# A change to a kernel

A Trainium2 kernel in raw Bass. Each change is traced through the code before it is run; then its result is given, and at the end why.

## The inputs

From the reference program:

~~~python
D_MODEL = 1024
BATCH = 1
SEQ = 256
DEPTH = 2
N_MIXERS = 2
N_META = 16
RMS_EPS = 1e-6
RET_HEADS = 4
RET_QK_DIM = D_MODEL // RET_HEADS
RET_V_DIM = 2 * D_MODEL // RET_HEADS
RET_CHUNK = 128
ROPE_BASE = 10000.0
LRU_WIDTH = D_MODEL
LRU_BLOCKS = 4
LRU_BLOCK_W = LRU_WIDTH // LRU_BLOCKS
LRU_C = 8.0
LRU_CONV_W = 4
LRU_CONV_LEFT = 2
FFN_HIDDEN = 3 * D_MODEL
FFN_CONV_W = 3
FFN_CONV_LEFT = 1
N_RET = (DEPTH + 1) // 2
N_LRU = DEPTH // 2
kernel_name = "hybrid_retention_rglru_convffn_encoder"
_drawn_inputs = setup_inputs
def setup_inputs(seed: int = 0) -> dict:
    key = jax.random.key(seed)
    ks = jax.random.split(key, 20)
    D, R, F, NB, bw = D_MODEL, LRU_WIDTH, FFN_HIDDEN, LRU_BLOCKS, LRU_BLOCK_W
    nrm = jax.random.normal
    a0 = jax.random.uniform(ks[12], (N_LRU, 2, R), jnp.float32, 0.9, 0.999)
    p = a0 ** (1.0 / LRU_C)
    lam = jnp.log(p) - jnp.log1p(-p)
    return {
        "x": nrm(ks[0], (BATCH, SEQ, D), jnp.float32),
        "meta_tokens": nrm(ks[1], (N_META, D), jnp.float32),
        "norm_gains": 1.0 + 0.05 * nrm(ks[2], (DEPTH, 4, D), jnp.float32),
        "ret_w_in": nrm(ks[3], (N_RET, D, 6 * D), jnp.float32) * D ** -0.5,
        "ret_w_out": nrm(ks[4], (N_RET, 2 * D, D), jnp.float32) * (2 * D) ** -0.5,
        "lru_w_in": nrm(ks[5], (N_LRU, D, 2 * R), jnp.float32) * D ** -0.5,
        "lru_conv_w": nrm(ks[6], (N_LRU, LRU_CONV_W, R), jnp.float32) * LRU_CONV_W ** -0.5,
        "lru_conv_b": 0.01 * nrm(ks[7], (N_LRU, R), jnp.float32),
        "lru_w_a": nrm(ks[8], (N_LRU, 2, NB, bw, bw), jnp.float32) * bw ** -0.5,
        "lru_b_a": 0.01 * nrm(ks[9], (N_LRU, 2, R), jnp.float32),
        "lru_w_i": nrm(ks[10], (N_LRU, 2, NB, bw, bw), jnp.float32) * bw ** -0.5,
        "lru_b_i": 0.01 * nrm(ks[11], (N_LRU, 2, R), jnp.float32),
        "lru_lambda": lam,
        "lru_w_out": nrm(ks[13], (N_LRU, R, D), jnp.float32) * R ** -0.5,
        "ffn_w_in": nrm(ks[14], (DEPTH, D, 2 * F), jnp.float32) * D ** -0.5,
        "ffn_conv_w": nrm(ks[15], (DEPTH, FFN_CONV_W, 2 * F), jnp.float32) * FFN_CONV_W ** -0.5,
        "ffn_conv_b": 0.01 * nrm(ks[16], (DEPTH, 2 * F), jnp.float32),
        "ffn_w_out": nrm(ks[17], (DEPTH, F, D), jnp.float32) * F ** -0.5,
    }
def setup_inputs(seed=0):
    import zlib
    import numpy as np
    out = dict(_drawn_inputs(seed))
    spreads = {}
    factors = {'lru_b_a': 45.412, 'lru_b_i': 27.139, 'ffn_conv_b': 3.056}
    for name, (base, spread) in spreads.items():
        noise = np.random.default_rng([zlib.crc32(name.encode()), seed]).standard_normal(out[name].shape)
        drawn = base * np.exp(spread * noise) if base else spread * noise
        out[name] = __import__('jax').numpy.asarray(drawn.astype(out[name].dtype))
    for name, factor in factors.items():
        out[name] = (out[name] * factor).astype(out[name].dtype)
    return out
~~~

## The kernel

This version passes the check below. Parts that the changes do not touch are left out, as marked.

~~~python
from contextlib import ExitStack
import concourse.bass as bass
from concourse import mybir
import numpy as np
F32 = mybir.dt.float32
F16 = mybir.dt.float16
ALU = mybir.AluOpType
ACTF = mybir.ActivationFunctionType
AX_X = mybir.AxisListType.X
P = 128
BANK = 512
EPS = 1e-6
W_SCALE = 2.0 ** 6
A_SCALE = 2.0 ** 4
UNSCALE = 1.0 / (W_SCALE * A_SCALE)
D = 1024
SEQ = 256
META = 16
T = SEQ + META
DT = D // P
HEADS = 4
FFN = 3 * D
FT = FFN // P
# ... lines 24 to 29 left out
HEAD_V = 2 * D // HEADS
DECAY_W = 2 * P + T
BLOCK = 32
TURNED = (0, 1, 3)
TOK_BLOCKS = -(-T // BLOCK)
PART_BLOCKS = -(-(T - 96) // BLOCK)
KC = 8
CW = 512
# ... lines 38 to 62 left out
SPLIT = T - 96
NORM_BASE = (0, DT, 3 * DT, 5 * DT)
PARTS = (slice(0, SPLIT), slice(SPLIT, T))
# ... lines 66 to 71 left out
ESTIMATE = {which: n + 1 for n, which in enumerate(_order)}
# ... lines 73 to 84 left out
def build(nc, tokens, gains, lru_pars, ffn_pars, chunks, ident, rope, decay, out):
    ctx = ExitStack()
    with ctx:
# ... lines 88 to 101 left out
        y_hi = sb("y_hi", [P, FT, T], F16)
        y_lo = sb("y_lo", [P, FT, T], F16)
        ident_sb = sb("ident_sb", [P, 2 * P])
        ones_sb = sb("ones_sb", [P, P])
# ... lines 106 to 112 left out
        rs0 = sb("rs0", [P, T])
        rs1 = sb("rs1", [P, T])
        roots = sb("roots", [P, T + TOK_BLOCKS * BLOCK])
        rs = roots[:, T:]
        rs_in = roots[:, 0:T]
        sq_sum = sb("sq_sum", [P, T])
        tok_part = rs1[:, BLOCK:BLOCK + TOK_BLOCKS]
# ... lines 120 to 146 left out
        osq = sq[:, 0:4, :]
# ... lines 148 to 199 left out
        ps = ctx.enter_context(nc.psum_tensor("ps", [P, 8, BANK], F32))
        X, Y = 0, 4
        GATE_SET = [X, Y, X, Y, Y, X, Y, X]
        STAT = X
        STAT_IN = [Y + 3, Y + 3, Y + 3, X + 3]
        STAT_AT = BANK - BLOCK
        HEAD_BANKS = [(X, Y), (Y, X), (X, Y), (Y, X)]
        FULL = [X, Y]
        PART_BANK = [(Y, X), (X, Y)]
# ... lines 209 to 284 left out
        sum_o = sem("sum_o")
        o_turned = sem("o_turned")
        part_turned = sem("part_turned")
        gn_up = sem("gn_up")
# ... lines 289 to 342 left out
        def _(sp):
# ... lines 344 to 373 left out
            for c in range(1, FFN0_IN):
# ... lines 375 to 377 left out
                if c == 1:
                    sp.dma_start(rope_sb[:], rope).then_inc(table_landed, 16)
                    sp.dma_start(ident_sb[:], ident).then_inc(ident_landed, 16)
# ... lines 381 to 410 left out
        def _(act):
            def prep(c, q, i=0):
                act.wait_ge(w_landed[c % 2][q // 2], landed(c) + 32 * i)
                if c in (GW0, GW1):
                    act.wait_ge(fylo_made, FFN_CHUNKS)
                elif c == GT0:
                    act.wait_ge(w_used, used(ffn_out(0, 2 * FFN_OUT_K - 2)))
                elif c == XR1:
                    act.wait_ge(w_used, used(FFN0_IN))
                elif c == FFN1_IN + 1:
                    act.wait_ge(w_used, used(LRU_OUT + 1))
                elif c == LRU_OUT + 1:
                    act.wait_ge(w_used, used(XR1))
                elif c >= 2 and c not in elsewhere:
                    act.wait_ge(w_used, freed(c, q) + 2 * SUB * i)
                act.activation(part(0, c, q), flat(stage, c, q), ACTF.Copy, scale=W_SCALE).then_inc(whi_made, 1)
            def estimate(bank, t0, up, n_up, n, times=1.0):
                act.wait_ge(up, n_up)
                if n > 1:
                    act.wait_ge(rs_made, n - 1)
                act.activation(rs0[:, t0:T], ps[:, bank, t0:T], ACTF.Abs_reciprocal_sqrt, scale=times,
                               bias=eps_sb[:, 0:1]).then_inc(rs_est, 1)
            def estimate_blocks(bank, up, n_up, n, size, at=0, blocks=TOK_BLOCKS):
                act.wait_ge(up, n_up)
                if n > 1:
                    act.wait_ge(rs_made, n - 1)
                act.activation(rs0[:, 0:blocks], ps[:, bank, at:at + blocks], ACTF.Abs_reciprocal_sqrt,
                               scale=1.0 / size, bias=eps_sb[:, 0:1]).then_inc(rs_est, 1)
# ... lines 439 to 443 left out
            def norm_input(i, t0):
                for first, count in ((0, 1), (1, 1), (2, 1), (3, 1), (4, 2), (6, 2)):
                    act.wait_ge(h_new, (i - 1) * DT + first + count)
# ... lines 447 to 483 left out
            def out_square(c, i, half, n, t0, q=SUB - 1):
# ... lines 485 to 488 left out
                bank = FULL[i] if i < 2 else (X, Y)[half]
# ... lines 490 to 512 left out
            def join_first(c):
# ... lines 514 to 517 left out
                estimate_blocks(PART_BANK[0][0], ms_up, MEAN[("post", 0, 0)], ESTIMATE[("post", 0, 0)], D, BANK // 2,
                                PART_BLOCKS)
# ... lines 520 to 578 left out
            def head_y(h):
                act.wait_ge(y_raw, h + 1)
                act.activation(y_hi[:, 4 * h:4 * h + 4, :], oT, ACTF.Copy).then_inc(yhi_made, 1)
            def head_squares(h):
                bank = HEAD_BANKS[h][0]
                act.wait_ge(o_up, h + 1)
                for n in range(4):
                    last = act.activation(osq[:, n, :], ps[:, bank + n, 0:T], ACTF.Square, scale=1.0 / A_SCALE ** 2)
                last.then_inc(o_sq, 1)
            for h in range(HEADS):
# ... lines 589 to 621 left out
                if h:
                    v_copy()
                    prep(c + 4, 0)
                    estimate_blocks(HEAD_BANKS[h][0] + 3, gn_up, h, ESTIMATE[("head", h - 1)], HEAD_V)
# ... lines 626 to 634 left out
                act.wait_ge(g_out, h + 1)
                act.activation(gT, gT, ACTF.Silu, scale=-0.5 * UNSCALE).then_inc(g_silu, 1)
                if h:
                    head_y(h - 1)
                    prep(c + 4, 1)
                if h == HEADS - 1:
                    head_squares(h)
                if h:
# ... lines 643 to 649 stand in the diff
            out_squares(c + 1, 0, 0, 0)
            for n in (3, 4):
                for q in range(SUB):
                    prep(c + n, q)
            join_first(c + 3)
            prep(FFN0_IN + 2, 0)
            prep(FFN0_IN + 2, 1)
            estimate_input(1, 0)
            def ffn_chunk(layer, first_in, j):
# ... lines 659 to 664 left out
                for n in range(4):
                    last = act.activation(u_cv[b][:, n, t0:T], u_in[b][:, n, t0:T], ACTF.Identity,
                                          scale=tap_col(layer, j, 1, n), bias=tap_col(layer, j, 3, n))
                last.then_inc(mid_tap, 1)
                for n in range(4):
                    last = act.activation(u_left[:, n, t0:T - 1], u_in[b][:, n, t0:T - 1], ACTF.Copy,
                                          scale=tap_col(layer, j, 0, n))
                last.then_inc(left_made, 1)
# ... lines 673 to 682 left out
                act.activation(y_hi[:, 2 * j:2 * j + 2, t0:T], u_y[b][:, :, t0:T], ACTF.Copy).then_inc(yhi_made, 1)
# ... lines 684 to 716 left out
            def gates(n):
                blk, d, s = n // 2, n % 2, GATE_SET[n]
                act.wait_ge(gates_up, n + 1)
                for to, base, first in ((lr, LBA, s), (li, LBI, s + 2)):
                    for m in range(2):
                        last = act.activation(to[blk][:, d, m, :], ps[:, first + m, 0:T], ACTF.Tanh,
                                              scale=UNSCALE / 2, bias=lpar(base, d * DT + 2 * blk + m))
                last.then_inc(r_out, 1)
            def pairs_of(blk):
                return [(d, m, d * DT + 2 * blk + m) for d in range(2) for m in range(2)]
            def block_exps(blk):
                act.wait_ge(r_out, 2 * blk + 2)
                for d, m, j in pairs_of(blk):
                    last = act.activation(la[blk][:, d, m, :], lr[blk][:, d, m, :], ACTF.Exp,
                                          scale=spc[:, 1, j:j + 1], bias=spc[:, 1, j:j + 1])
                last.then_inc(exps, 1)
            def block_tanhs(blk):
                act.wait_ge(exps, blk + 1)
                for d, m, j in pairs_of(blk):
                    last = act.activation(lr[blk][:, d, m, :], lr[blk][:, d, m, :], ACTF.Tanh,
                                          scale=spc[:, 0, j:j + 1], bias=spc[:, 0, j:j + 1])
                last.then_inc(rates, 1)
# ... lines 739 to 749 left out
            def lru_y_last():
                act.wait_ge(ly_first, 1)
                act.activation(y_hi[:, 6, T0_LRU_OUT:T], xc[:, 6, T0_LRU_OUT:T], ACTF.Copy).then_inc(yhi_first, 1)
                act.wait_ge(ly_raw, 4)
                act.activation(y_hi[:, 7, T0_LRU_OUT:T], xc[:, 7, T0_LRU_OUT:T], ACTF.Copy).then_inc(yhi_made, 1)
            def lru_y(blk):
                act.wait_ge(ly_raw, blk + 1)
                act.activation(y_hi[:, 2 * blk:2 * blk + 2, T0_LRU_OUT:T],
# ... lines 758 to 859 left out
        def _(dve):
            step = [0]
            def mark(ins):
                step[0] += 1
                ins.then_inc(dve_step, 1)
                return step[0]
            def after(n):
                dve.wait_ge(dve_step, n)
            def link(ins):
                after(mark(ins))
            def prep(c, q, i=0):
                dve.wait_ge(whi_made, SUB * c + q + 1 + 2 * SUB * i)
                if c in (GW0, GW1):
                    dve.wait_ge(fylo_made, FFN_CHUNKS)
                elif c >= 2 and c not in elsewhere:
                    dve.wait_ge(w_used, freed(c, q) + 2 * SUB * i)
                dve.scalar_tensor_tensor(out=part(1, c, q), in0=flat(stage, c, q), scalar=W_SCALE, in1=part(0, c, q),
                                         op0=ALU.mult, op1=ALU.subtract).then_inc(wlo_made, 1)
            def rsqrt(to, bank, t0, n, times=1.0):
                dve.wait_ge(rs_est, n)
                if times == 1.0:
                    link(dve.tensor_tensor(rs1[:, t0:T], rs0[:, t0:T], rs0[:, t0:T], ALU.mult))
                else:
                    link(dve.scalar_tensor_tensor(out=rs1[:, t0:T], in0=rs0[:, t0:T], scalar=times, in1=rs0[:, t0:T],
                                                  op0=ALU.mult, op1=ALU.mult))
                link(dve.scalar_tensor_tensor(out=rs1[:, t0:T], in0=ps[:, bank, t0:T], scalar=EPS / times,
                                              in1=rs1[:, t0:T], op0=ALU.add, op1=ALU.mult))
                dve.scalar_tensor_tensor(out=to[:, t0:T], in0=rs1[:, t0:T], scalar=3.0, in1=rs0[:, t0:T],
                                         op0=ALU.subtract, op1=ALU.mult).then_inc(rs_made, 1)
                dve.wait_ge(rs_made, n)
            def token_blocks(v):
                flat = v.rearrange("p a t -> p (a t)")
                turned = flat[:, 2 * T:2 * T + TOK_BLOCKS * BLOCK]
                link(dve.transpose(turned, flat[:, 0:TOK_BLOCKS * BLOCK]))
                return dve.tensor_reduce(out=tok_part, in_=turned.rearrange("p (b j) -> p b j", j=BLOCK),
                                         op=ALU.add, axis=AX_X)
            def rsqrt_blocks(to, bank, n, size, at=0, blocks=TOK_BLOCKS):
                est, root = rs0[:, 0:blocks], rs1[:, 0:blocks]
                dve.wait_ge(rs_est, n)
                link(dve.scalar_tensor_tensor(out=root, in0=est, scalar=1.0 / size, in1=est, op0=ALU.mult, op1=ALU.mult))
                link(dve.scalar_tensor_tensor(out=root, in0=ps[:, bank, at:at + blocks], scalar=EPS * size, in1=root,
                                              op0=ALU.add, op1=ALU.mult))
                link(dve.scalar_tensor_tensor(out=root, in0=root, scalar=3.0, in1=est, op0=ALU.subtract, op1=ALU.mult))
                dve.transpose(to.rearrange("p (b j) -> p b j", j=BLOCK),
                              root.unsqueeze(2).to_broadcast([P, blocks, BLOCK])).then_inc(rs_made, 1)
                dve.wait_ge(rs_made, n)
# ... lines 906 to 915 left out
            def out_scale(i, t0):
                for dt in range(4):
                    dve.wait_ge(m_sq, i * DT + dt + 1)
                    last = dve.tensor_scalar(mT[:, dt, t0:T], ps[:, FULL[i] + dt, t0:T], gain(2 * i + 1, dt), None,
                                             ALU.mult)
                last.then_inc(m_scaled, 1)
            def rsqrt_part(i, part):
                cols = PARTS[part]
                dve.wait_ge(rs_est, ESTIMATE[("post", i, part)])
                link(dve.tensor_tensor(rs1[:, cols], rs0[:, cols], rs0[:, cols], ALU.mult))
                link(dve.scalar_tensor_tensor(out=rs1[:, cols], in0=part_mean(i, part, cols), scalar=EPS,
                                              in1=rs1[:, cols], op0=ALU.add, op1=ALU.mult))
                dve.scalar_tensor_tensor(out=rs[:, cols], in0=rs1[:, cols], scalar=3.0, in1=rs0[:, cols],
                                         op0=ALU.subtract, op1=ALU.mult).then_inc(rs_made, 1)
                dve.wait_ge(rs_made, ESTIMATE[("post", i, part)])
            def part_low(i, part, pair):
                dve.wait_ge(ahi_made, (i + 1) * DT + DT * (i + part) + 2 * pair + 2)
                for dt in (2 * pair, 2 * pair + 1):
                    last = dve.scalar_tensor_tensor(out=a_lo[:, dt, PARTS[part]], in0=hT[:, dt, PARTS[part]],
                                                    scalar=gain(2 * i + 2, dt), in1=a_hi[:, dt, PARTS[part]],
                                                    op0=ALU.mult, op1=ALU.subtract)
                last.then_inc(alo_made, 2)
            def residual_part(i, part):
                cols = PARTS[part]
                dve.wait_ge(m_scaled, i + 1)
                for pair in range(4):
# ... lines 942 to 944 left out
                    link(dve.tensor_tensor(mT[:, two, cols], mT[:, two, cols],
                                           rs[:, cols].unsqueeze(1).to_broadcast([P, 2, cols.stop - cols.start]),
# ... lines 947 to 953 left out
            def part_blocks():
# ... lines 955 to 957 left out
                link(dve.tensor_tensor(rs0[:, cols], sq[:, 4, cols], sq[:, DT - 1, cols], ALU.add))
                turned = rs1[:, 2 * BLOCK:(2 + PART_BLOCKS) * BLOCK]
                link(dve.transpose(turned, rs0[:, 0:PART_BLOCKS * BLOCK]))
                dve.tensor_reduce(out=tok_part[:, 0:PART_BLOCKS], in_=turned.rearrange("p (b j) -> p b j", j=BLOCK),
# ... lines 962 to 973 left out
            def residual_parts(i):
                if i:
                    rsqrt_part(i, 0)
                else:
                    rsqrt_blocks(rs[:, 0:PART_BLOCKS * BLOCK], PART_BANK[0][0], ESTIMATE[("post", 0, 0)], D, BANK // 2,
                                 PART_BLOCKS)
# ... lines 980 to 987 left out
                mark(dve.tensor_tensor(two, two, sq[:, 2:4, :], ALU.add))
# ... lines 989 to 992 left out
                if i + 1 in TURNED:
                    link(dve.tensor_tensor(sq[:, 0, :], sq[:, 0, :], sq[:, 1, :], ALU.add))
                    token_blocks(sq).then_inc(sum_h, 1)
                else:
                    dve.tensor_tensor(sq_sum[:], sq[:, 0, :], sq[:, 1, :], ALU.add).then_inc(sum_h, 1)
            def residual(i, t0):
                rsqrt(rs, STAT, t0, ESTIMATE[("post", i)])
                def scaled(n, count):
                    tiles = slice(JOIN_ORDER[n], JOIN_ORDER[n] + count)
                    dve.wait_ge(m_scaled, i + JOIN_ORDER[n] + count)
                    return dve.tensor_tensor(mT[:, tiles, t0:T], mT[:, tiles, t0:T],
                                             rs[:, t0:T].unsqueeze(1).to_broadcast([P, count, T - t0]), ALU.mult)
# ... lines 1005 to 1015 left out
                step_four = mark(scaled(4, 2))
                low(3)
                after(step_four)
                added(4, 2)
                step_six = mark(scaled(6, 2))
                low(4)
                after(step_six)
# ... lines 1023 to 1031 left out
                dve.wait_ge(h_sq, (i + 1) * DT + 4)
                mark(dve.tensor_tensor(two, two, four, ALU.add))
                if i == 2:
                    prep(FFN1_IN + 1, 1)
                    prep(FFN1_IN + 1, 2)
                dve.wait_ge(h_sq, (i + 2) * DT)
                link(dve.tensor_tensor(six, six, sq[:, 6:8, t0:T], ALU.add))
                link(dve.tensor_tensor(two, two, six, ALU.add))
                link(dve.tensor_tensor(sq[:, 0, t0:T], sq[:, 0, t0:T], sq[:, 1, t0:T], ALU.add))
                token_blocks(sq).then_inc(sum_h, 1)
            dve.memset(eps_sb[:], EPS).then_inc(eps_set, 1)
            dve.wait_ge(x_landed[0], 16)
            norms = gains_sb.rearrange("p (i w d) -> p i w d", w=2, d=DT)
            dve.tensor_scalar(a_hi[:, 0, :], hT[:, 0, :], gain(0, 0), A_SCALE, ALU.mult, ALU.mult).then_inc(ahi_made, 1)
            dve.wait_ge(ahi_made, 1)
            dve.tensor_scalar(norms[:, :, 0, :], norms[:, :, 0, :], A_SCALE, None, ALU.mult).then_inc(gain_ready, 1)
            dve.tensor_scalar(norms[:, :, 1, :], norms[:, :, 1, :], -UNSCALE / 2, None, ALU.mult)
            dve.wait_ge(gain_ready, 1)
            for dt in range(DT):
                norm_low(0, dt, dt, 0)
                if dt < KC - 2:
                    if dt % 2:
# ... lines 1054 to 1070 left out
            token_blocks(sq).then_inc(sum_h, 1)
# ... lines 1072 to 1074 left out
            def times_rs(dst, first, t0=0):
                return dve.tensor_tensor(dst[:, :, t0:T], ps[:, first:first + 4, t0:T],
                                         rs_in[:, t0:T].unsqueeze(1).to_broadcast([P, 4, T - t0]), ALU.mult)
            def v_evict(h):
                bank = HEAD_BANKS[h][0] if h else Y
                dve.wait_ge(w_used, used(RET_IN[h]))
                dve.transpose(v_blocks, ps[:, bank:bank + 4, 0:2 * P])
                dve.transpose(v_edge, ps[:, bank:bank + 4, T - 32:T]).then_inc(v_out, 1)
            def head_gated(h):
                bank = HEAD_BANKS[h][0]
# ... lines 1085 to 1088 left out
                dve.scalar_tensor_tensor(out=oT, in0=ps[:, bank:bank + 4, 0:T], scalar=-0.5 / A_SCALE, in1=gT,
                                         op0=ALU.mult, op1=ALU.mult).then_inc(o_gated, 1)
            def head_y(h):
                dve.wait_ge(o_gated, h + 1)
                dve.tensor_tensor(oT, oT, rs[:, 0:T].unsqueeze(1).to_broadcast([P, 4, T]),
                                  ALU.mult).then_inc(y_raw, 1)
            def head_low(h):
                dve.wait_ge(yhi_made, h + 1)
                dve.tensor_tensor(y_lo[:, 4 * h:4 * h + 4, :], oT, y_hi[:, 4 * h:4 * h + 4, :],
                                  ALU.subtract).then_inc(ylo_made, 1)
            def parameters():
                dve.wait_ge(par_landed, 32)
                taps = cpar.rearrange("p l c (t g n) -> p (l c) t g n", t=4, g=2)
                for g in range(2):
                    scale = A_SCALE if g == 0 else 1.0
                    last = dve.tensor_scalar(taps[:, :, 0:3, g, :], taps[:, :, 0:3, g, :], scale * -UNSCALE / 2, None,
                                             ALU.mult)
                last = dve.tensor_scalar(taps[:, :, 3, 0, :], taps[:, :, 3, 0, :], A_SCALE, None, ALU.mult)
                last.then_inc(par_raw, 1)
# ... lines 1108 to 1135 left out
            for h in range(HEADS):
                c = RET_IN[h]
                A, G = HEAD_BANKS[h]
# ... lines 1139 to 1143 left out
                if h == 0:
                    dve.wait_ge(rst_up, 1)
                    for n, (_, m) in enumerate(TOK_TILES):
                        last = dve.tensor_scalar(rs_tok[0:m, n:n + 1], ps[0:m, Y + 3, n * P:n * P + 1],
                                                 -0.5 * UNSCALE * A_SCALE, None, ALU.mult)
                    link(last)
# ... lines 1150 to 1162 left out
                for x, op in ((0, ALU.subtract), (1, ALU.add)):
                    mark(dve.tensor_tensor(rot[:, x], qk[:, x], cos, ALU.mult))
# ... lines 1165 to 1171 left out
                if h:
                    dve.wait_ge(sum_o, h)
                    token_blocks(osq).then_inc(o_turned, 1)
# ... lines 1175 to 1177 left out
                def v_halves():
                    for n, (_, m) in enumerate(TOK_TILES):
                        dve.wait_ge(vs_out, NTT * h + n + 1)
                        dve.tensor_scalar(vsum[0:m, n, 1:2], vsum[0:m, n, 0:1], -1.0 / HEAD_V, None,
                                          ALU.mult).then_inc(vmean, 1)
                    for n, (_, m) in enumerate(TOK_TILES):
# ... lines 1184 to 1187 left out
                        last = dve.scalar_tensor_tensor(out=to, in0=vs[n][0:m], scalar=vsum[0:m, n, 1:2],
                                                        in1=v_hi4[0:m, n], op0=ALU.add, op1=ALU.subtract)
                    last.then_inc(vlo_made, 1)
# ... lines 1191 to 1198 left out
                for n, m, first_key in ((0, P, 0), (1, P, P), (2, EDGE, T - EDGE)):
                    last = dve.tensor_tensor(sT[0:m, n, :], ps[0:m, A + n, 0:T],
                                             decay_sb[0:m, h, 2 * P - first_key:2 * P - first_key + T], ALU.mult)
                last.then_inc(s_dec, 1)
                dve.tensor_tensor(s_hi[R_KEY:P, 2, :], ps[EDGE:2 * EDGE, A + 2, 0:T],
                                  decay_sb[EDGE:2 * EDGE, h, 2 * P - T + 2 * EDGE:2 * P + 2 * EDGE], ALU.mult)
                if h:
                    rsqrt_blocks(rs, A + 3, ESTIMATE[("head", h - 1)], HEAD_V)
# ... lines 1207 to 1216 left out
                if h + 1 < HEADS:
# ... lines 1218 to 1220 left out
                        v_evict(h + 1)
                if h:
                    head_low(h - 1)
                if h + 1 < HEADS:
                    prep(c + 4, 3)
                    if h:
                        v_evict(h + 1)
                else:
# ... lines 1229 to 1241 stand in the diff
            parameters()
            out_scale(0, 0)
            for n in (3, 4):
                for q in range(SUB):
                    prep(c + n, q)
            for n in (1, 2, 3):
                part_add(0, n)
            part_blocks()
# ... lines 1250 to 1255 left out
            def ffn_chunk(layer, first_in, j):
# ... lines 1257 to 1266 left out
                for n in range(4):
                    last = dve.scalar_tensor_tensor(
                        out=u_cv[b][:, n, t0:T - 1], in0=u_in[b][:, n, t0 + 1:T], scalar=tap_col(layer, j, 2, n),
                        in1=u_cv[b][:, n, t0:T - 1], op0=ALU.mult, op1=ALU.add)
                last.then_inc(right_tap, 1)
# ... lines 1272 to 1281 left out
                dve.tensor_tensor(y_lo[:, 2 * j:2 * j + 2, t0:T], u_y[b][:, :, t0:T], y_hi[:, 2 * j:2 * j + 2, t0:T],
# ... lines 1283 to 1305 left out
            def x_evict(k):
                dve.wait_ge(w_used, used((XR0, XR1)[k]))
                times_rs(x_raw[k], (X, Y)[k]).then_inc(x_out, 1)
            def x_tap(k, pair, tap):
                shift = tap - LRU_LEFT
                a, b = max(0, -shift), T - max(0, shift)
                for n in (2 * pair, 2 * pair + 1):
                    j = 4 * k + n
                    dve.wait_ge(x_mid, j + 1)
                    last = dve.scalar_tensor_tensor(
                        out=xc[:, j, a:b], in0=x_raw[k][:, n, a + shift:b + shift], scalar=lpar(LC, tap * DT + j),
                        in1=xc[:, j, a:b], op0=ALU.mult, op1=ALU.add)
                return last
            def x_taps(k, pair, taps):
                for tap in taps:
                    if tap == LRU_TAPS - 1:
                        x_tap(k, pair, tap).then_inc(x_conv, 1)
                    else:
                        tapped = mark(x_tap(k, pair, tap))
                        after(tapped)
# ... lines 1326 to 1329 left out
            def gated_x(blk):
                x_both = xc[:, 2 * blk:2 * blk + 2, :].unsqueeze(1).to_broadcast([P, 2, 2, T])
                dve.wait_ge(r_out, 2 * blk + 2)
                return mark(dve.scalar_tensor_tensor(out=li[blk], in0=li[blk], scalar=1.0, in1=x_both, op0=ALU.add,
# ... lines 1334 to 1338 left out
            def lru_v(blk, gated):
                dve.wait_ge(q_made, blk + 1)
                after(gated)
                dve.scalar_tensor_tensor(out=li[blk], in0=la[blk], scalar=2.0, in1=li[blk], op0=ALU.subtract,
                                         op1=ALU.mult).then_inc(v_made, 1)
            def lru_a(blk):
                dve.wait_ge(v_made, blk + 1)
                return mark(dve.tensor_scalar(la[blk], la[blk], -1.0, 1.0, ALU.mult, ALU.add))
            def lru_drive(blk):
                dve.wait_ge(root, blk + 1)
                dve.wait_ge(v_made, blk + 1)
                return mark(dve.tensor_tensor(li[blk], li[blk], lr[blk], ALU.mult))
            def lru_scan(blk, driven, a=None):
                after(driven)
                if a is None:
                    dve.wait_ge(a_made, blk - 1)
                else:
                    after(a)
                decay_of = a_late.get(blk, la[blk])
                for d, h, t0 in ((0, hf, 0), (1, hb, T0_LRU_OUT)):
                    for m in range(2):
                        way = slice(None, None, 1 - 2 * d)
                        last = dve.tensor_tensor_scan(h[:, 2 * blk + m, t0:T][:, way], decay_of[:, d, m, t0:T][:, way],
                                                      li[blk][:, d, m, t0:T][:, way], 0.0, ALU.mult, ALU.add)
                last.then_inc(scanned, 1)
# ... lines 1364 to 1367 left out
            def gate_evict(k):
                if k == 0:
                    dve.wait_ge(w_used, used(GT0))
                    times_rs(ggel[0], X, T0_LRU_OUT).then_inc(gt_out, 1)
                else:
                    for two in (0, 2):
                        dve.wait_ge(w_used, used(GT1, two + 1))
                        last = dve.tensor_tensor(ggel[1][:, two:two + 2, T0_LRU_OUT:T], ps[:, Y + two:Y + two + 2, T0_LRU_OUT:T],
                                                 rs_in[:, T0_LRU_OUT:T].unsqueeze(1).to_broadcast([P, 2, T - T0_LRU_OUT]),
                                                 ALU.mult)
                    last.then_inc(gt_out, 1)
# ... lines 1379 to 1392 left out
            def lru_y_low(blk):
                two = slice(2 * blk, 2 * blk + 2)
                dve.wait_ge(yhi_made, Y_LRU + blk + 1)
                dve.tensor_tensor(y_lo[:, two, T0_LRU_OUT:T], xc[:, two, T0_LRU_OUT:T],
                                  y_hi[:, two, T0_LRU_OUT:T], ALU.subtract).then_inc(ylo_made, 1)
# ... lines 1398 to 1506 left out
        def _(pool):
            step = [0]
            def link(ins):
                step[0] += 1
                ins.then_inc(pool_step, 1)
                pool.wait_ge(pool_step, step[0])
            def sum_parts(i):
                pool.wait_ge(m_sq, i * DT + 2)
                ins = pool.tensor_tensor(sq_sum[:], sq[:, 0, :], sq[:, 1, :], ALU.add)
                for dt in (2, 3):
                    link(ins)
                    pool.wait_ge(m_sq, i * DT + dt + 1)
                    ins = pool.tensor_tensor(sq_sum[:], sq_sum[:], sq[:, dt, :], ALU.add)
# ... lines 1520 to 1522 left out
                for n in range((4, 3)[i]):
# ... lines 1524 to 1526 left out
                    ins = pool.tensor_tensor(sq_sum[:, cols], sq_sum[:, cols], sq[:, 4 + n, cols], ALU.add)
                ins.then_inc(sum_m, 1)
            pool.memset(last_keys[:, :, 2:4, :], 0.0).then_inc(last_set, 1)
            pool.memset(ones_sb[:], 1.0 / D).then_inc(ones_set, 1)
            for h in range(HEADS - 1):
                pool.wait_ge(o_sq, h + 1)
                link(pool.tensor_tensor(osq[:, 0:2, :], osq[:, 0:2, :], osq[:, 2:4, :], ALU.add))
                pool.tensor_tensor(osq[:, 0, :], osq[:, 0, :], osq[:, 1, :], ALU.add).then_inc(sum_o, 1)
# ... lines 1535 to 1539 left out
        def _(pe):
# ... lines 1541 to 1544 left out
            def chunk(c, banks, xh, xl, k0, t0, first=True, last=True, need=None, i=0, stat=None, stat_k=KC - 1,
                      bank3=None, ks=range(KC)):
                wh, wl = weights(c)
                for k in ks:
                    if k % 2 == 0 or k == ks[0]:
                        pe.wait_ge(wlo_made, SUB * c + k // 2 + 1 + 2 * SUB * i)
                    if need:
                        need(k0 + k)
                    if stat and k == stat_k:
                        stat()
                    for n in range(4):
                        if bank3 and k == 0 and n == 3:
                            bank3()
                        col = slice(n * P, (n + 1) * P)
                        mm = three(ps[:, banks + n, t0:T], wh[:, k, col], wl[:, k, col],
                                   xh[:, k0 + k, t0:T], xl[:, k0 + k, t0:T],
                                   first and k == 0, last and k == KC - 1)
                    if k % 2 == 1:
                        mm.then_inc(w_used, 1)
# ... lines 1564 to 1621 left out
            def chunk_normed(c, i, t0):
                wh, wl = weights(c)
                for first in range(0, KC, 2):
                    two = [(at, JOIN_ORDER[at]) for at in (first, first + 1)]
                    late = first >= KC - 4
                    if late:
                        pe.wait_ge(whi_made, SUB * c + first // 2 + 1)
                    else:
                        pe.wait_ge(wlo_made, SUB * c + max(JOIN_ORDER[first] // 2, 1) + 1)
                    for at, k in two:
# ... lines 1632 to 1634 left out
                        for n in range(4):
                            col = slice(n * P, (n + 1) * P)
                            pe.matmul(ps[:, X + n, t0:T], wh[:, k, col], a_hi[:, k, t0:T], start=at == 0, stop=False)
                            if not late:
                                pe.matmul(ps[:, X + n, t0:T], wl[:, k, col], a_hi[:, k, t0:T], start=False, stop=False)
                    for at, k in two:
                        if at == KC - 1:
                            for k_low in JOIN_ORDER[KC - 4:]:
                                if k_low == KC - 2:
                                    pe.wait_ge(m_scaled, i - 1 + DT)
                                    pe.wait_ge(whi_made, SUB * (c + 1) + 1)
                                    for k_next in range(2):
                                        high_products(c + 1, Y, t0, k_next)
                                if k_low % 2 == 0:
                                    pe.wait_ge(wlo_made, SUB * c + k_low // 2 + 1)
                                for n in range(4):
                                    mm = pe.matmul(ps[:, X + n, t0:T], wl[:, k_low, n * P:(n + 1) * P],
                                                   a_hi[:, k_low, t0:T], start=False, stop=False)
                        pe.wait_ge(alo_made, NORM_BASE[i] + at + 1)
                        for n in range(4):
                            mm = pe.matmul(ps[:, X + n, t0:T], wh[:, k, n * P:(n + 1) * P], a_lo[:, k, t0:T],
                                           start=False, stop=at == KC - 1)
                    if first in (2, KC - 2):
                        mm.then_inc(w_used, 2)
            def normed_parts(c, i, k_mean):
                wh, wl = weights(c)
                bank = PART_BANK[i - 1][0]
                for part, cols in enumerate(PARTS):
                    for pair in range(KC // 2):
# ... lines 1664 to 1667 left out
                        for k in (2 * pair, 2 * pair + 1):
                            pe.wait_ge(ahi_made, NORM_BASE[i] + DT * part + k + 1)
                            for n in range(4):
                                col = slice(n * P, (n + 1) * P)
                                pe.matmul(ps[:, bank + n, cols], wh[:, k, col], a_hi[:, k, cols], start=k == 0,
                                          stop=False)
                                pe.matmul(ps[:, bank + n, cols], wl[:, k, col], a_hi[:, k, cols], start=False,
                                          stop=False)
                        pe.wait_ge(alo_made, NORM_BASE[i] + DT * part + 2 * pair + 2)
                        for k in (2 * pair, 2 * pair + 1):
                            for n in range(4):
                                mm = pe.matmul(ps[:, bank + n, cols], wh[:, k, n * P:(n + 1) * P], a_lo[:, k, cols],
# ... lines 1680 to 1682 left out
            def part_sum(i, part):
                if (i, part) == (0, 0):
                    pe.wait_ge(ones_set, 1)
                    pe.wait_ge(part_turned, 1)
                    pe.matmul(part_mean(0, 0, PARTS[0])[:, 0:PART_BLOCKS], ident_sb[:, P:2 * P],
                              tok_part[:, 0:PART_BLOCKS], start=True, stop=True).then_inc(ms_up, 1)
                    return
                o = part_mean(i, part, PARTS[part])
                if part:
                    pe.wait_ge(sum_m, 2 * i + 2)
                    mm = pe.matmul(o, ones_sb[:], sq_sum[:, PARTS[1]], start=True, stop=i == 0)
                    if i:
                        pe.wait_ge(m_sq_b, 4 * i + 4)
                        mm = pe.matmul(o, ones_sb[:], sq[:, DT - 1, PARTS[1]], start=False, stop=True)
                    mm.then_inc(ms_up, 1)
                else:
                    pe.wait_ge(part_added, 3 * i + 3)
                    pe.matmul(o, ones_sb[:], sq[:, 4, PARTS[0]], start=True, stop=False)
                    pe.wait_ge(m_sq, i * DT + DT)
                    pe.matmul(o, ones_sb[:], sq[:, DT - 1, PARTS[0]], start=False, stop=True).then_inc(ms_up, 1)
            def part_product(i, part, n, c, k, k0, first, last):
                wh, wl = weights(c)
                col, cols = slice(n * P, (n + 1) * P), PARTS[part]
                return three(part_out(i, part, n), wh[:, k, col], wl[:, k, col], y_hi[:, k0 + k, cols],
                             y_lo[:, k0 + k, cols], first, last)
            def part_chunk(c, i, part, k0, first, ks=range(KC)):
                if part and first and ks[0] == 0:
                    pe.wait_ge(m_scaled, i + 1)
                for k in ks:
                    if part == 0 and k % 2 == 0:
                        pe.wait_ge(wlo_made, SUB * c + k // 2 + 1)
                    for n in range(4):
                        mm = part_product(i, part, n, c, k, k0, first and k == 0, False)
                    if part and k % 2 == 1:
                        mm.then_inc(w_used, 1)
            def last_part(c, i, part, k0, ks=range(KC), ns=range(4), between=None):
                if part == 0:
                    pe.wait_ge(wlo_made, SUB * c + ks[-1] // 2 + 1)
                for n in ns:
                    for k in ks:
# ... lines 1723 to 1725 left out
                    if ks[-1] == KC - 1:
                        mm.then_inc(w_used if part else part_up, 1)
            def mean_input(i, t0):
                def issue():
# ... lines 1730 to 1732 left out
                    if i in TURNED:
                        o, ones, sums = ps[:, STAT_IN[i], STAT_AT:STAT_AT + TOK_BLOCKS], ident_sb[:, P:2 * P], tok_part
                    else:
                        o, ones, sums = ps[:, STAT_IN[i], t0:T], ones_sb[:], sq_sum[:, t0:T]
                    pe.matmul(o, ones, sums, start=True, stop=True).then_inc(ms_up, 1)
                return issue
            def stat_in_read(i):
                return lambda: pe.wait_ge(rs_made, ESTIMATE[("pre", i)])
            def mean_part(i, t0, dt, start=False):
# ... lines 1742 to 1747 left out
                mm = pe.matmul(ps[:, STAT, t0:T], ones_sb[:],
                               sq_sum[:, t0:T] if dt is None else sq[:, dt, t0:T], start=start, stop=dt == DT - 1)
                if dt == DT - 1:
                    mm.then_inc(ms_up, 1)
            def keep_clock(k):
                for _ in range(24):
                    pe.matmul(ps[:, STAT + 1, 0:T], y_hi[:, k, 0:P], y_hi[:, k + 1, :], start=True, stop=True)
            one_high, one_row = [nc.const_aps.tensor(1.0, [P, n], mybir.dt.bfloat16) for n in (P, T)]
            for _ in range(18):
# ... lines 1757 to 1769 stand in the diff
                pe.wait_ge(v_out, 1)
                pe.wait_ge(ident_landed, 16)
                for n, (m0, m) in enumerate(TOK_TILES):
                    mm = pe.transpose(ps[0:m, Y + 3, n * P:(n + 1) * P], rs_in[:, m0:m0 + m], ident_sb[:, 0:P])
                mm.then_inc(rst_up, 1)
            chunk_first()
            for h in range(HEADS):
                c = RET_IN[h]
                A, G = HEAD_BANKS[h]
                if h:
                    pe.wait_ge(v_out, h + 1)
                    chunk(c + 1, A, a_hi, a_lo, 0, 0)
                    pe.wait_ge(o_sq, h)
                    pe.wait_ge(o_gated, h)
                    chunk(c + 2, G, a_hi, a_lo, 0, 0)
                else:
                    chunk_bank3_last(c + 1, A, a_hi, a_lo, 0, mean_input(0, 0), 4, between=turned_root)
                    chunk(c + 2, G, a_hi, a_lo, 0, 0, bank3=lambda: pe.wait_ge(rst_made, 1))
                pe.wait_ge(rot_done, 2 * h + 2)
                if h:
                    head_norm(h - 1, A + 3)
# ... lines 1791 to 1804 left out
                if h + 1 < HEADS:
                    chunk(RET_IN[h + 1], G, a_hi, a_lo, 0, 0)
                else:
                    chunk(RET_OUT, X, y_hi, y_lo, 0, 0, last=False, need=heads, ks=range(4))
                pe.wait_ge(vlo_made, h + 1)
                pe.wait_ge(slo_made, h + 1)
                for e in range(4):
                    if h and e == 3:
                        pe.wait_ge(rs_made, ESTIMATE[("head", h - 1)])
                    col = slice(e * P, (e + 1) * P)
                    for n in range(2):
                        three(ps[:, A + e, 0:T], v_hi[:, n, col], v_lo[:, n, col], s_hi[:, n, :], s_lo[:, n, :],
                              n == 0, False)
                    if e == 0:
                        pe.wait_ge(v_again, h + 1)
                    mm = pe.matmul(ps[:, A + e, 0:T], v_hi[:, 2, col], s_hi[:, 2, :],
# ... lines 1821 to 1829 stand in the diff
            part_chunk(c + 2, 0, 1, 0, True, range(4))
            part_sum(0, 0)
            part_chunk(c + 2, 0, 1, 0, True, range(4, KC))
            last_part(c + 3, 0, 1, KC)
            def ffn_in(layer, first_in, i_sub):
                t0 = ffn_first(layer)
                if layer == 0:
                    normed_parts(first_in, i_sub, 2)
# ... lines 1838 to 1841 left out
                with pe.Fori(0, FFN_CHUNKS // 2 - 1) as i:
                    for b in range(2):
                        pe.wait_ge(u_out, layer * FFN_CHUNKS + b + 1 + 2 * i)
                        chunk(first_in + 2 + b, FFN_BANKS[layer][b], a_hi, a_lo, 0, t0, i=i)
# ... lines 1846 to 1848 left out
            for n in range(2 * FFN_OUT_K - 1):
# ... lines 1850 to 1855 left out
                else:
                    chunk(ffn_out(0, n), FULL[1], y_hi, y_lo, kg * KC, 0, kg == 0, kg == FFN_OUT_K - 1, need=gated(0))
# ... lines 1858 to 1878 left out
            chunk_bank3_last(XR1, Y, a_hi, a_lo, 0, mean_input(2, 0), 2, stat_in_read(2))
            lru_gates(0, [(x_out, 1), (x_out, 2), (r_out, 1), (r_out, 2)])
            pe.wait_ge(r_out, 3)
            chunk(GT0, X, a_hi, a_lo, 0, T0_LRU_OUT)
# ... lines 1883 to 1886 left out
            for n in range(4):
                col = slice(n * P, (n + 1) * P)
                for k in range(KC):
                    mm = three(ps[:, Y + n, T0_LRU_OUT:T], wh[:, k, col], wl[:, k, col], a_hi[:, k, T0_LRU_OUT:T],
# ... lines 1891 to 1894 left out
            for blk in range(2):
                pe.wait_ge(yhi_made, Y_LRU + blk + 1)
                for half in range(2):
# ... lines 1898 to 1901 left out
                    if half == 0:
                        for m in range(4):
                            for kk in range(2):
                                k, o = 2 * blk + kk, ps[:, X + m, T0_LRU_OUT:T]
                                for w in (wh, wl):
                                    pe.matmul(o, w[:, 2 * q + kk, m * P:(m + 1) * P], y_hi[:, k, T0_LRU_OUT:T],
                                              start=k == 0 and w is wh, stop=False)
                        pe.wait_ge(ylo_made, HEADS + blk + 1)
                    for m in range(4):
                        col = slice(m * P, (m + 1) * P)
                        for kk in range(2):
                            k, o = 2 * blk + kk, ps[:, (X, Y)[half] + m, T0_LRU_OUT:T]
                            if half == 0:
                                mm = pe.matmul(o, wh[:, 2 * q + kk, col], y_lo[:, k, T0_LRU_OUT:T], start=False,
                                               stop=False)
                            else:
                                mm = three(o, wh[:, 2 * q + kk, col], wl[:, 2 * q + kk, col],
                                           y_hi[:, k, T0_LRU_OUT:T], y_lo[:, k, T0_LRU_OUT:T], k == 0, False)
                    mm.then_inc(w_used, 1)
            wh, wl = weights(LRU_OUT + 1)
            def late_product(w, y, blk, half, m, stop=False):
                for kk in range(2):
                    k, at = 2 * blk + kk, 4 * half + 2 * (blk - 2) + kk
                    mm = pe.matmul(ps[:, (X, Y)[half] + m, T0_LRU_OUT:T], w[:, at, m * P:(m + 1) * P],
# ... lines 1926 to 1932 left out
            late_products(wh, y_hi, 2, 0)
            late_products(wl, y_hi, 2, 0)
            pe.wait_ge(whi_made, SUB * (LRU_OUT + 1) + 3)
            late_products(wh, y_hi, 2, 1)
            pe.wait_ge(ylo_made, HEADS + 3)
            late_products(wh, y_lo, 2, 0)
            late_products(wh, y_lo, 2, 1)
            pe.wait_ge(yhi_first, 1)
            for kk in range(2):
                if kk:
                    pe.wait_ge(yhi_made, Y_LRU + 4)
                for m in range(4):
                    pe.matmul(ps[:, X + m, T0_LRU_OUT:T], wh[:, 2 + kk, m * P:(m + 1) * P], y_hi[:, 6 + kk, T0_LRU_OUT:T],
                              start=False, stop=False)
            pe.wait_ge(whi_made, SUB * (LRU_OUT + 1) + 4)
            late_products(wh, y_hi, 3, 1)
            pe.wait_ge(wlo_made, SUB * (LRU_OUT + 1) + 2)
            late_products(wl, y_hi, 3, 0)
            pe.wait_ge(ylo_made, HEADS + 4)
            for m in range(4):
                mm = late_product(wh, y_lo, 3, 0, m, True)
# ... lines 1954 to 2009 left out
def weight_chunks(inputs):
# ... lines 2011 to 2038 left out
    first = of[0].reshape(P, KC, CW)
# ... lines 2040 to 2075 left out
~~~

## The check

Each version is built for the chip and then run in the instruction-level simulator with its race detector on. The run must end, and the outputs must be finite and agree with the reference within bounds. A version can fail by a data race, a semaphore race, a deadlock, NaN or inf, wrong values, a read of memory that it has not written, or a refusal by the build. The simulator fills memory that was never written with NaN and refuses most reads of bytes that still belong to an earlier tile.

## Change 1, to the kernel above

~~~diff
--- before.py
+++ after.py
@@ -643,7 +643,7 @@
                     prep(c + 4, 2)
                 prep(c + 4, 3)
             c = RET_OUT
-            estimate(Y, 0, gn_up, HEADS, ESTIMATE[("head", HEADS - 1)], D / HEAD_V)
+            estimate_blocks(Y, gn_up, HEADS, ESTIMATE[("head", HEADS - 1)], HEAD_V)
             head_y(HEADS - 1)
             for q in range(SUB):
                 prep(c + 2, q)
@@ -1229,13 +1229,15 @@
                     prep(c + 4, 1)
                     dve.wait_ge(o_sq, HEADS)
                     link(dve.tensor_tensor(osq[:, 0:2, :], osq[:, 0:2, :], osq[:, 2:4, :], ALU.add))
-                    dve.tensor_tensor(osq[:, 0, :], osq[:, 0, :], osq[:, 1, :], ALU.add).then_inc(sum_o, 1)
+                    summed = mark(dve.tensor_tensor(osq[:, 0, :], osq[:, 0, :], osq[:, 1, :], ALU.add))
                     head_gated(h)
+                    after(summed)
+                    token_blocks(osq).then_inc(o_turned, 1)
                     prep(c + 4, 2)
-                    prep(c + 4, 3)
             c = RET_OUT
-            rsqrt(rs, Y, 0, ESTIMATE[("head", HEADS - 1)], D / HEAD_V)
+            rsqrt_blocks(rs, Y, ESTIMATE[("head", HEADS - 1)], HEAD_V)
             head_y(HEADS - 1)
+            prep(c + 1, 3)
             head_low(HEADS - 1)
             for q in range(SUB):
                 prep(c + 2, q)
@@ -1757,13 +1759,10 @@
                 pe.matmul(ps[:, X, 0:T], one_high, one_row, start=True, stop=True)
             def head_norm(h, bank):
                 if h == HEADS - 1:
-                    pe.wait_ge(sum_o, HEADS)
                     pe.wait_ge(o_gated, HEADS)
-                    o, ones, sums = ps[:, bank, 0:T], ones_sb[:], osq[:, 0, :]
-                else:
-                    pe.wait_ge(o_turned, h + 1)
-                    o, ones, sums = ps[:, bank, 0:TOK_BLOCKS], ident_sb[:, P:2 * P], tok_part
-                pe.matmul(o, ones, sums, start=True, stop=True).then_inc(gn_up, 1)
+                pe.wait_ge(o_turned, h + 1)
+                pe.matmul(ps[:, bank, 0:TOK_BLOCKS], ident_sb[:, P:2 * P], tok_part, start=True,
+                          stop=True).then_inc(gn_up, 1)
             def heads(k):
                 pe.wait_ge(ylo_made, k // 4 + 1)
             def turned_root():
@@ -1821,9 +1820,8 @@
                                    start=False, stop=True)
                 mm.then_inc(o_up, 1)
             c = RET_OUT
-            chunk(c, X, y_hi, y_lo, 0, 0, last=False, need=heads, stat=lambda: head_norm(HEADS - 1, Y), stat_k=7,
-                  ks=range(4, KC))
-            chunk(c + 1, X, y_hi, y_lo, KC, 0, first=False, need=heads)
+            chunk(c, X, y_hi, y_lo, 0, 0, last=False, need=heads, ks=range(4, KC))
+            chunk(c + 1, X, y_hi, y_lo, KC, 0, first=False, need=heads, stat=lambda: head_norm(HEADS - 1, Y), stat_k=0)
             part_chunk(c + 2, 0, 0, 0, True)
             for half in (range(KC // 2), range(KC // 2, KC)):
                 last_part(c + 3, 0, 0, KC, half)
~~~

### Trace

1. Hunks in order.
 - ACT after the head loop: `estimate(Y, 0, gn_up, ...)` becomes `estimate_blocks(Y, gn_up, ...)`. It touches ps bank Y, rs0, gn_up, rs_est.
 - DVE, last head: the second osq add no longer increments sum_o. `token_blocks(osq)` now writes osq, tok_part (inside rs1) and o_turned, and `prep(c + 4, 3)` leaves this spot.
 - DVE after the loop: `rsqrt` becomes `rsqrt_blocks` (rs0, rs1, rs, rs_made), and `prep(c + 1, 3)` is placed after head_y.
 - PE: head_norm is always the nine-column form with ident_sb and tok_part.
 - PE: the stat call moves from chunk c, k = 7, to chunk c + 1, k = 0.

2. Sizes. T = 272, TOK_BLOCKS = 9, so 288 columns. PART_BLOCKS = ceil(176/32) = 6, so 192 columns. PARTS[0] is columns 0:176. For head 3, (A, G) = (Y, X).

3. Are the osq accesses ordered? The first add is linked. The second is marked, and `after(summed)` precedes token_blocks. token_blocks transposes flat 0:288 into flat 544:832, which is osq[:,2] and the first 16 columns of osq[:,3]; only the completed first add read those. Source columns 272:288 are osq[:,1,0:16], written squares, hence finite. The operands are SBUF 32x32 blocks, as the Trainium skill's Vector engine page allows for the DVE transpose. `after(summed)` closes this.

4. Is tok_part (rs1[:,32:41]) free? Its last PE reader is head_norm(2), giving gn_up = 3. ACT's estimate waits for that, and DVE waited on rs_est for head 2 in `rsqrt_blocks(rs, A + 3, ...)` earlier in trip h = 3. The root columns rs1[:,0:9] are disjoint. The next writer, part_blocks, follows the head 3 rsqrt_blocks, which waits on rs_est, after gn_up = 4. Ordered.

5. Semaphore counts. Pool gives sum_o 1, 2, 3, and DVE waits `sum_o, h` up to 3; the deleted fourth increment had its only printed wait deleted too. o_turned receives 1, 2, 3 in trips h = 1, 2, 3, then 4, and head_norm(3) waits for 4. gn_up reaches 4 and estimate_blocks waits HEADS = 4. These agree.

6. Can the new PE position deadlock? PE runs chunk c, k = 4..7, with heads(4..7) asking ylo_made 2. At chunk c + 1, k = 0, it needs the first quarter of the weights (DVE made it before head_gated) and heads(8), ylo_made 3. `head_low(h - 1)` at h = 3 gives 3. Then stat waits o_gated 4 and o_turned 4; both come from DVE instructions whose printed waits need o_sq 4 and earlier results. DVE next does prep quarter 2, then waits rs_est, served by ACT after gn_up 4. Then comes head_y, the last quarter, and head_low. PE needs ylo_made 4 only at k = 4 and quarter 3 only at k = 6. There is no cycle among the printed waits. The names RET_IN[3] + 4 and RET_OUT + 1 must be one chunk; the definition is left out, but with `RET_IN[h]` followed by c+1 and c+2 and by RET_OUT, the parts agree. wlo_made still counts quarter 3 before those of c + 2.

7. PSUM bank Y. ACT's squares read Y..Y+3, then signal o_sq 4, DVE waits, and o_turned reaches PE. DVE's gated product ends at o_gated 4, waited on by head_norm. The matmul with start=True opens and ends its own group in Y, while RET_OUT accumulates in X..X+3. The reads of Y by ACT and DVE end before head_low(3); chunk c + 1 at k = 4 waits on `heads(12)`, before part_chunk can overwrite Y. No collision.

8. Arithmetic. The reduce gives sums per quadrant, and ident_sb[:,P:2P] adds the four quadrants, as in heads 0 to 2. The size is HEAD_V in both ACT and DVE. The root is (ms+eps)·est² − 3, times est, about −2 rsqrt, matching the −0.5 in head_gated. rs has 288 columns, so the [P, 9, 32] transpose output fits and stays out of rs_in.

9. What did the removed `estimate` write that still has a reader? It wrote `rs0[:, t0:T]` with t0 = 0, all 272 columns. The replacement writes `rs0[:, 0:blocks]`, nine columns. Readers after it: rsqrt_blocks reads 0:9, which is fine. Then DVE runs part_blocks:
 `link(dve.tensor_tensor(rs0[:, cols], sq[:, 4, cols], sq[:, DT - 1, cols], ALU.add))`
 `link(dve.transpose(turned, rs0[:, 0:PART_BLOCKS * BLOCK]))`
 The transpose reads rs0[:,0:192]. Its purpose is part 0's sum; the sums it joins exist on PARTS[0] = 0:176. The definition of cols is in lines 955 to 957, left out. If cols is PARTS[0], columns 176:192 are not covered by the add.

10. Could cols reach 192? Columns 176:192 of sq[:,4] and sq[:,7] belong to part 1, whose squares come later in `last_part(c + 3, 0, 1, KC)`. That PE call is issued after `part_sum(0, 0)` and may overlap DVE. A read that wide would touch bytes ACT rewrites for part 1. So the printed structure points at 0:176, without proving it.

11. Who else fills rs0[:,176:192] first? The pre-norm of input 0 is in TURNED and its mean has nine columns; the estimate for it is in omitted lines, but nine columns is all that PSUM holds. Heads 0 to 2 use estimate_blocks, columns 0:9. The full-width writer printed, `estimate` for later norms, and the part estimates run after part_blocks. In the earlier version the head 3 estimate filled all 272 columns with finite numbers, which hid the 16 extra columns. Now none of the printed writers reaches them.

12. Consequence. Block 5 takes columns 160:192. After the transpose, partitions with p mod 32 ≥ 16 hold the unwritten values there, and the reduce puts NaN in tok_part[:,5] on those partitions. The matmul `ident_sb[:, P:2 * P]` by `tok_part[:, 0:PART_BLOCKS]` contracts over partitions, and 0·NaN is NaN, so column 5 becomes NaN on every partition. That covers tokens 160 to 175, which are real. It is not harmless padding.

13. Weighing. Ordering, counts, bank use and scaling all close. The one fault found is the read of rs0[:,176:192] by part_blocks, whose only earlier full-width writer was removed. It is met on every schedule, unless the omitted cols is wider or an omitted line writes rs0. The forecast is a read of never-written memory at that transpose, with NaN in the norm behind it.

Verdict before the run: it reads memory that it has not written, or goes out of bounds (chance of passing: 17 in 100).

### Result

The version read memory that it had not written, or went out of bounds.

~~~text
RuntimeError: Attempt to read data for sbuf tensor rs0 (id: 27) accessed memory that's partially uninitialized
~~~

## Trying a fix

Steps 9, 11 and 12 found it: `rs0` in the message is the tile whose columns 176:192 `part_blocks` transposes and the removed full-width `estimate` used to fill. A repair can write finite values there first; doing so beside the reader keeps the nine-column head norm.

~~~diff
--- before.py
+++ after.py
@@ -956,4 +956,5 @@
                 dve.wait_ge(m_sq, DT)
                 dve.wait_ge(part_added, 3)
+                link(dve.memset(rs0[:, SPLIT:PART_BLOCKS * BLOCK], 0.0))
                 link(dve.tensor_tensor(rs0[:, cols], sq[:, 4, cols], sq[:, DT - 1, cols], ALU.add))
                 turned = rs1[:, 2 * BLOCK:(2 + PART_BLOCKS) * BLOCK]
~~~

The linked memset completes before the transpose reads columns 176:192, and the head 3 estimate touches only columns 0:9. Zero sums give finite roots for the padding, and part 1 rewrites those `rs` columns. The part 1 estimate waits on `rs_made`, after this read. The extra `dve_step` count goes through `link`, so later values shift together. A remaining risk is an ordering or count in the left-out lines that the first fault hid. Chance of passing: 88 in 100.

The patched version passed the check.

The pass confirms that giving `rs0[:, 176:192]` finite values removes the fault, and that the nine-column head norm works with it. The patch cures the fault and keeps the whole change; it costs one linked memset in `part_blocks`. Any DVE memset of these columns ordered before the transpose would serve as well. The definition of `cols` is left out, but the two runs together show that the add does not fill all of columns 176:192: a memset of only those columns removed the fault. The patched version was not run on a chip.

## Why change 1 failed

The rule for a read like this DVE transpose's is that memory must be written before it is read, padding included; it comes from the check. Before the change, the full-width head 3 estimate protected these lines.

Harm on a chip depends on leftover bytes (not run). Finite leftovers reach only the rows for tokens 176 to 191, outside part 0, because the fold multiplies them by zero elsewhere. A leftover NaN or inf would spoil tokens 160 to 175 too.

The trace in hindsight. The forecast was right. Step 9 decided it by asking what the replaced `estimate` had written and who still read it; step 11 found no other printed writer of the extra columns. One remark in step 10 does not hold: part 1's last products do not overlap the add in `part_blocks`. PE issues `last_part(c + 3, 0, 1, KC)` only after `part_sum(0, 0)`, which waits on `part_turned`. By its name and use that semaphore is likely raised at the end of `part_blocks` (the increment itself is left out), so the squares for part 1 come later. The forecast did not rest on that remark. Steps 9 and 10 rested on the left-out definition of `cols`, and step 11 on left-out ScalarE lines. Step 12's NaN follows from the simulator's fill; the run stopped at the read, so it was not seen. The ordering, count and bank conclusions of steps 3 to 7 are supported by the patched version passing with only the linked memset added.

To carry over. When a full-width write to a scratch buffer is narrowed, list every later read of that buffer and compare widths. A transpose rounded up to whole 32-column blocks may read columns that only the old write had filled.
